# A change to a kernel

A Trainium2 kernel in raw Bass. Each change is traced through the code before it is run; then its result is given, and at the end why.

## The inputs

From the reference program:

~~~python
D_MODEL = 1024
BATCH = 1
SEQ = 256
DEPTH = 1
HEAD_DIM = 64
MIX_WIDTH = D_MODEL
ATTN_HEADS = 6
ATTN_KV_HEADS = 2
ATTN_GROUP = ATTN_HEADS // ATTN_KV_HEADS
ATTN_WIDTH = ATTN_HEADS * HEAD_DIM
ATTN_KV_WIDTH = ATTN_KV_HEADS * HEAD_DIM
WINDOW = 128
BLOCK_Q = 128
N_BUCKETS = 32
MAX_EXACT = N_BUCKETS // 2
MAX_DISTANCE = WINDOW
RWKV_HEADS = 6
RWKV_HEAD_DIM = 64
RWKV_WIDTH = RWKV_HEADS * RWKV_HEAD_DIM
D_DECAY_LORA = 32
D_AAA_LORA = 32
D_MV_LORA = 16
D_GATE_LORA = 64
RWKV_SHIFT_COLS = 3 * RWKV_WIDTH + D_DECAY_LORA + D_AAA_LORA + D_GATE_LORA
MEM_TOKENS = 256
MEM_HEADS = 4
MEM_WIDTH = MIX_WIDTH - ATTN_WIDTH - RWKV_WIDTH
IN_BASE = ATTN_WIDTH + 2 * ATTN_KV_WIDTH + RWKV_SHIFT_COLS + MEM_WIDTH
D_FF = 2816
CONV_WIDTH = 3
EPS = 1e-6
GN_EPS = 64e-5
L2_EPS = 1e-12
MOBA_HEADS = 8
MOBA_HEAD_DIM = 64
MOBA_BLOCK = 256
MOBA_TOPK = 3
MOBA_Q_CHUNK = 64
DIFF_HEADS = 4
DIFF_HEAD_DIM = 64
ATTN_Q_BLOCK = 128
ROPE_THETA = 10000.0
N_GROUPS = 4
EXPERT_TOPK = 2
def setup_inputs(seed=0):
    out = dict(first_inputs(seed))
    for name, value in second_inputs(seed + 1).items():
        if name != "x":
            out[name + "_2"] = value
    return out
def setup_inputs(seed=0):
    import zlib
    import numpy as np
    out = dict(_drawn_inputs(seed))
    spreads = {}
    factors = {'attn_q_norm': 3.748,
     'attn_k_norm': 3.945,
     'attn_sinks': 8.0,
     'rwkv_w2': 2.744,
     'rwkv_k_k': 3.917,
     'rwkv_ln_b': 7.286,
     'mem_norm_g': 5.857,
     'mem_q_norm': 8.0,
     'mem_k_norm': 8.0,
     'conv_b': 3.394,
     'b_ada_2': 3.362,
     'norm1_g_2': 8.0,
     'lambda_q1_2': 8.0,
     'lambda_k1_2': 8.0,
     'lambda_q2_2': 3.106,
     'lambda_k2_2': 7.409,
     'diff_subln_g_2': 8.0,
     'norm2_g_2': 7.447,
     'b_group_2': 8.0,
     'b_expert_2': 22.271,
     'final_g_2': 8.266}
    for name, (base, spread) in spreads.items():
        noise = np.random.default_rng([zlib.crc32(name.encode()), seed]).standard_normal(out[name].shape)
        drawn = base * np.exp(spread * noise) if base else spread * noise
        out[name] = jnp.asarray(drawn.astype(out[name].dtype))
    for name, factor in factors.items():
        out[name] = (out[name] * factor).astype(out[name].dtype)
    return out
~~~

## The kernel

This version passes the check below. Parts that the changes do not touch are left out, as marked.

~~~python
import math
import numpy as np
import concourse.bass as bass
from concourse import mybir
T = 256
D = 1024
NEG = -1.0e30
LAM0 = 0.8 - 0.6 * math.exp(-0.3 * 0)
NSLOT = 32
NE = 32
def const_layout():
    names = [("ident", 128), ("ones", 128), ("cos", 256), ("sin", 256),
# ... lines 13 to 15 left out
    at, off = {}, 0
    for n, w in names:
        at[n] = (off, w)
# ... lines 19 to 21 left out
    at, width = const_layout()
# ... lines 23 to 74 left out
SEMS = ["par", "par1", "par2", "x_io", "mem", "cst", "cst2", "bias", "gb", "rt", "done", "go0", "go1", "go2",
        *[f"ring{i}" for i in range(10)],
        "pc", "par_v", "nsc", "nve", "npe", "nhi", "nlo", "ht1", "ft2", "fs_v", "fs_a",
        "rp", "rp_sb", "shift", "qp", "qk_sb", "sv_sb", "bias_mm", "bias_v", "band", "lam",
        "hs_mm", "hs_v", "hs_r", "rq_mm", "rq", "qn_mm", "qn", "cp", "ada_k", "ada_d", "ada_w", "ada_sum", "ada", "md",
# ... lines 80 to 88 stand in the diff
                                                "dn", "os", "cb", "y")], "first", "f_a", "f_v"]
class Count:
# ... lines 91 to 97 left out
        self.eng, self.seen = eng, {}
    def wait_ge(self, sem, value):
        if self.seen.get(id(sem), 0) < value:
            self.eng.wait_ge(sem, value)
            self.seen[id(sem)] = value
def block_kernel(nc, A, out):
    from contextlib import ExitStack
    F = mybir.dt.float32
    R = mybir.dt.float32r
# ... lines 107 to 110 left out
    MUL, ADD, SUB, MAX, MIN, EQ = ALU.mult, ALU.add, ALU.subtract, ALU.max, ALU.min, ALU.is_equal
    CL, CW = const_layout()
    CA, CT = CL["bo"][0], CL["turn"][0]
    BASE = 16512
    ctx = ExitStack()
    with ctx:
        s = {n: ctx.enter_context(nc.semaphore("s_" + n)) for n in SEMS}
        def sb(name, off, n, dt=F):
            if off + n > 53208:
                raise ValueError(name)
            return nc.alloc_sbuf_tensor_at(name, [128, n], dt, offset=BASE + 4 * off)[:, :]
        def v(ap, n):
            return ap.rearrange("p (n t) -> p n t", n=n)
        def bc(ap, shape):
            return ap.to_broadcast(shape)
        psum_all = ctx.enter_context(nc.psum_tensor("ps", [128, 4096], F))[:, :]
        psum = [psum_all[:, 512 * i:512 * i + 512] for i in range(8)]
        scratch = nc.dram_tensor("bias_scratch", [6, 384], F, kind="Internal")
        RB, P1 = 12288, 31904
# ... lines 130 to 154 left out
        cat = sb("cat", 41264, 2048)
# ... lines 156 to 162 left out
        Zf = sb("zf", 50848, 1536)
# ... lines 164 to 174 left out
        slotr = [sb(f"wr{i}", 4096 * i, 4096, R) for i in range(3)]
# ... lines 176 to 189 left out
        MK = sb("mk", RB, 3072)
        Mrb = sb("mrb", RB + 3072, 1536)
        MBd = sb("mbd", RB + 4608, 768)
        Moff = sb("moff", RB + 5376, 768)
        XZ = sb("xz", RB + 6144, 1536)
        T1 = sb("t1", RB + 7680, 768)
        rhs_b = sb("rhs", RB + 8448, 384)
        sa_b = sb("sa", RB + 8832, 384)
        ysq = sb("ysq", RB + 9216, 384)
        acc67 = sb("acc67", 51376, 1024)
# ... lines 200 to 206 stand in the diff
        Ub = [sb(f"ub{i}", 49328 + 1024 * i, 1024) for i in range(2)]
        xn2 = sb("xn2", 47264, 2048)
# ... lines 209 to 211 left out
        rot = [sb("rot0", 42144, 512), sb("rot1", 49312, 512)]
# ... lines 213 to 215 left out
        om = [sb(f"om{z}", 49824 + 1024 * z, 1024, R) for z in range(2)]
# ... lines 217 to 244 left out
        C = {n: cst[:, o:o + w] for n, (o, w) in CL.items() if o < CA}
# ... lines 246 to 295 left out
        def wcols(ap, c0, n, at=0):
# ... lines 297 to 301 left out
        class Chunk:
            def __init__(self, name, parts, slot_no, before, tok):
                self.name, self.parts, self.slot_no, self.before, self.tok = name, parts, slot_no, before, tok
                self.ap = SLOTS[slot_no]
        SLOTS = slot + more
        chunks, held, counts = {}, {}, [0] * 10
        def place(name, slot_no, *parts):
            counts[slot_no] += 16 * len(parts)
# ... lines 310 to 316 stand in the diff
            return ("ada", i), wcols(w_ada, 512 * i, 512)
        for slot_no, (name, part) in [(0, (("in", 0), wcols(w_in[512:1024, :], 1664, 512, 2048))), (1, (("in", 1), wcols(w_in, 1024, 512))),
# ... lines 319 to 322 left out
            place(name, slot_no, part)
# ... lines 324 to 327 left out
        late = [*[(("up", i), (wcols(w_up, 256 * i, 256), wcols(w_up, 2816 + 256 * i, 256, 2048))) for i in range(11)],
                *[(("down", i), (wcols(w_dn[512 * i:min(512 * i + 512, 2816), :], 0, 1024),)) for i in range(6)],
                *[(("in2", i), (wcols(w_in2, 512 * c, 512),)) for i, c in enumerate(ORD2)],
                (("pm", 0), (wcols(A["w_proj_moba_2"][0, :, :], 0, 1024),)), (("pd", 0), (wcols(A["w_proj_diff_2"][0, :, :], 0, 1024),)),
                *[(("out2", i), (wcols(w_o2, 512 * i, 512),)) for i in range(2)]]
        for i, (name, parts) in enumerate(late):
            if i == 11:
                for n in range(8, 12):
# ... lines 336 to 342 stand in the diff
                    (lambda sl: sl, A["w_down_2"][0, e, :, :].rearrange("(p c) n -> p (c n)", c=4))]
        order = [(e_, z) for e_ in range(NE - 2) for z in range(3)] + [(NE - 2, 0), (NE - 2, 1), (NE - 1, 0), (NE - 1, 1), (NE - 2, 2)]
        RUNS = [(40608, 1024), (45032, 1024), (24576 + o_ + 512, 512), (26880, 512), (46384, 384), (24576 + CL["sin"][0], 640)]
        runs = [sb(f"run{i}", o, n) for i, (o, n) in enumerate(RUNS)]
# ... lines 347 to 351 left out
        def run_columns(a, b):
            got, at = [], 0
            for run, (o, n) in zip(runs, RUNS):
                lo, hi = max(a, at), min(b, at + n)
# ... lines 356 to 377 left out
        def half_w(j):
            k = halves[j][1].shape[1]
            n = halves[j][1].shape[2]
            return [sp_r[j % 3][z][:, 0:k * n].rearrange("p (k n) -> p k n", k=k) for z in range(2)]
# ... lines 382 to 395 left out
        free = {b: [] for b in range(8)}
        kv, ka, kp_ = Count(), Count(), Count()
        def take(q, b):
            for w in free[b]:
                q.wait_ge(*w)
            return psum[b]
        def mm(q, o, l, r, start=True, stop=True):
            return q.eng.matmul(o, l, r, start=start, stop=stop, skip_group_check=True)
# ... lines 404 to 406 left out
        def mm3(q, o, l, r, start, stop):
            mm(q, o, l[0], r[0], start, False)
            mm(q, o, l[0], r[1], False, False)
            return mm(q, o, l[1], r[0], False, stop)
        PAR = [(0, 0, 16), (0, 16, n_first), (1, 0, 128), (2, 0, n_par - 256)]
        def par_pe(q, i, b):
            r, _, n = PAR[i]
# ... lines 414 to 478 left out
        def norm_ve(q, n, src, dst, after=(), hs=(0, 1), order=None):
# ... lines 480 to 494 left out
        def feat_pe(q, n, src, freed, hs=(0, 1)):
            for h in hs:
                for k in range(0, 8, 4):
# ... lines 498 to 505 left out
                    t.then_inc(s["npe"], 1)
                    free[b] = [freed(2 * h + k // 4)]
        def feat_ve(q, n, dst, gcol, sem, parts=None, hs=(0, 1)):
            e = q.eng
            for h in hs:
                for k in range(0, 8, 4):
                    i = 2 * h + k // 4
                    o = v(dst, 8)[:, k:k + 4, 128 * h:128 * h + 128]
                    q.wait_ge(s["npe"], 4 * n + i + 1)
                    e.tensor_tensor(o, v(psum[FB[n][i]], 4), bc(gcol[:, k:k + 4].unsqueeze(2), [128, 4, 128]), MUL).then_inc(s[sem], 1)
# ... lines 516 to 522 stand in the diff
                for k in range(0, 8, 4):
                    i = 2 * h + k // 4
                    sl = (slice(None), slice(k, k + 4), slice(128 * h, 128 * h + 128))
                    q.wait_ge(s[sem], per * (i + 1))
                    q.eng.activation(v(parts[0], 8)[sl], v(src, 8)[sl], ACT.Copy).then_inc(s["nhi"], 1)
# ... lines 528 to 532 left out
        def proj_pe(q, o, w, c0, act_v, ks=range(8)):
# ... lines 534 to 537 left out
        W_HI = {9: 0, 4: 1, 5: 3, 6: 2, ("q", 0): 1, ("q", 1): 5, 0: 4, 1: 0}
# ... lines 539 to 544 left out
        def whole(ch, c0, r=False):
            return (slotr if r else slot)[ch.slot_no].rearrange("p (k n) -> p k n", k=8)[:, :, c0:c0 + 128]
        def w_hi_sc(q, w):
            ch, c0 = w_of(w)
            q.wait_ge(*ch.tok)
# ... lines 550 to 557 left out
            q.eng.activation(v(w_hi[W_HI[w]], 8), whole(ch, c0), ACT.Copy).then_inc(s["nhi"], 1)
        def w_lo_ve(q, w):
            ch, c0 = w_of(w)
            q.wait_ge(s["nhi"], HI_AT[w])
            q.eng.tensor_tensor(whole(ch, c0, True), whole(ch, c0), v(w_hi[W_HI[w]], 8).bitcast(F), SUB).then_inc(s["nlo"], 1)
        def piece(a, i):
            return v(a, 8)[:, 4 * (i % 2):4 * (i % 2) + 4, 128 * (i // 2):128 * (i // 2) + 128]
        def h_hi_sc(q):
            for i in range(4):
                q.wait_ge(s["ht1"], i + 1)
                q.eng.activation(piece(hT_hi, i), piece(hT1, i), ACT.Copy).then_inc(s["nhi"], 1)
        def h_lo_ve(q):
            for i in range(4):
                q.wait_ge(s["nhi"], i + 1)
                q.eng.tensor_tensor(piece(hT_lo, i), piece(hT1, i), piece(hT_hi, i).bitcast(F), SUB).then_inc(s["nlo"], 1)
        def split_pe(q, o, w, ks):
            ch, c0 = w_of(w)
            q.wait_ge(s["nlo"], HI_AT[w])
            hi, lo = v(w_hi[W_HI[w]], 8), whole(ch, c0, True)
# ... lines 577 to 624 left out
        QPAIRS = [(0, 1, ("in", 0), 256, 3), (2, 3, ("in", 3), 0, 1), (4, 5, ("in", 3), 256, 2), (6, 7, ("kv", 0), 0, 0)]
# ... lines 626 to 628 left out
        def qpair_pe(q, n):
            i, _, name, c0, b = QPAIRS[n]
# ... lines 631 to 635 left out
            for z in range(4):
                h = z // 2
                o, ks = psum[b][:, 256 * h:256 * h + 256], range(4 * (z % 2), 4 * (z % 2) + 4)
# ... lines 639 to 643 left out
        def qpair_sc(q, n):
            i, _, _, _, b = QPAIRS[n]
# ... lines 646 to 887 left out
        UNITS = [("mem", pr, blk) for pr in range(2) for blk in range(2)] + [("win", pr, blk) for pr in range(3) for blk in range(2)]
        NA = len(UNITS)
        A1_STEPS = 3 * NA + 6
        catv = v(cat, 8)
# ... lines 892 to 909 left out
        def attn_pe(q, g):
# ... lines 911 to 921 left out
            if u is not None:
                kind, pr, blk, nk, w, P, st = unit1_of(u)
                if kind == "mem":
                    qt, ks = qkv[:, pr, :], [hrow(qkv[:, 6 + pr, :], h) for h in range(2)]
                else:
                    qt, ks = qkv[:, 2 + pr, :], [hrow(qkv[:, 5, :] if (2 * pr + h) // 3 == h else kb, h) for h in range(2)]
# ... lines 928 to 1013 left out
        RKEYS = [("lo", p, i) for p in range(3) for i in range(3)] + [("kk", i) for i in range(3)]
        RKEYS += [("vt", c) for c in range(2)] + [("bt", z) for z in range(2)] + [("bs", i) for i in range(3)]
        RKEYS += [("g", c, i, z) for c in range(2) for i in range(3) for z in range(2)] + [("d", k) for k in range(4)] + [("off", z) for z in range(2)] + [("rhs0",)]
        for lv in range(1, 6):
            RKEYS += [(k, lv, a) for k in "tu" for a in range(2)]
        RKEYS += [("t6", 0), ("t6", 1), ("u6", 0), ("u6", 1), ("sa", 0), ("st",), ("y", 0), ("rhs1",), ("sa", 1), ("tr", 0), ("y", 1), ("tr", 1)]
        RN = {k: n + 1 for n, k in enumerate(RKEYS)}
# ... lines 1021 to 1040 left out
        XZs = XZ.rearrange("p (s z t) -> p s z t", s=12, z=2)
        T1s, MBs, Mos = v(T1, 12), v(MBd, 12), v(Moff, 12)
        Zfs = v(Zf, 12)
        bsv, ggv = v3(bs), v3(gg)
        su_iu = cst[:, CL["SU"][0]:CL["SU"][0] + 256]
        LO, HI = slice(0, 64), slice(64, 128)
# ... lines 1047 to 1053 left out
        def of_block(ap, c):
            return ap.rearrange("p (z c i) t -> p z c i t", z=2, c=2)[:, :, c, :, :]
# ... lines 1056 to 1149 left out
        def bsum_pe(q):
            q.wait_ge(s["r_bs"], 2)
            for i in range(3):
                b = RB_["bs", i]
                mm(q, take(q, b)[:, 0:256], C["bo"], bsv[:, i, :]).then_inc(s["r_mm"], 1)
                free[b] = [(s["r_bs"], 3 + i)]
        def bonus_ve(q):
            e = q.eng
            for i in range(3):
                q.wait_ge(s["r_mm"], RN["bs", 2])
# ... lines 1160 to 1180 left out
        def vt_ve(q):
            e = q.eng
            for c in range(2):
                b = rbank("vt", c)[:, 0:384].rearrange("p (h k) -> p h k", h=6)
                m = vmu[:, 6 * c:6 * c + 6]
                q.wait_ge(s["r_mm"], RN["vt", c])
# ... lines 1187 to 1190 left out
                e.tensor_tensor(VT[:, 384 * c:384 * c + 384].rearrange("p (h k) -> p h k", h=6), b, bc(m.unsqueeze(2), [128, 6, 64]), ADD).then_inc(s["r_T"], 1)
        def bt_sc(q):
            q.wait_ge(s["band"], 3)
            for z, dst in enumerate((BT, KT_)):
                q.wait_ge(s["r_mm"], RN["bt", z])
                q.eng.activation(dst, rbank("bt", z)[:, 0:384], ACT.Copy).then_inc(s["r_bt"], 1)
        def rwkv_gp(q):
            e = q.eng
            def unit(dst, n):
                return e.tensor_copy(v(dst, n), bc(C["Ic"].unsqueeze(1), [128, n, 64]))
# ... lines 1201 to 1207 left out
            q.wait_ge(s["r_bs"], 8)
            e.memset(Mrb, 0.0).then_inc(s["r_z"], 1)
# ... lines 1210 to 1226 stand in the diff
                for i in range(3):
                    n = 3 * c + i
                    bs_ = [take(q, 4 + 2 * (n % 2) + z) for z in range(2)]
                    for k, cols in ((0, slice(0, 128)), (1, slice(128, 384))):
                        for z in range(2):
                            o = slice(64 * z, 64 * z + 64)
# ... lines 1233 to 1260 left out
            q.wait_ge(s["r_m"], 12)
# ... lines 1262 to 1269 left out
            q.wait_ge(s["r_d"], 12)
            for lv in range(1, 6):
                for a in range(2):
                    take(q, 4 + 2 * a)
                    take(q, 5 + 2 * a)
                    if lv > 1:
                        q.wait_ge(s["r_u"], 2 * lv - 3 + a)
# ... lines 1277 to 1298 left out
            q.wait_ge(s["r_of"], 2)
            for c in range(2):
# ... lines 1301 to 1303 left out
                q.wait_ge(s["r_u"], 10)
# ... lines 1305 to 1310 left out
            for c in range(2):
                b = take(q, 6 + c)
                q.wait_ge(s["r_t"], 11 + c)
# ... lines 1314 to 1335 left out
            def solve(c, b):
                for z, i in PAIRS64:
                    t = mm(q, b[:, 64 * (3 * z + i):64 * (3 * z + i) + 64], Zfs[:, slot_of(c, z, i), :], rhs_b[:, 64 * (3 * z + i):64 * (3 * z + i) + 64])
# ... lines 1339 to 1341 left out
            for n, (z, i) in enumerate(PAIRS64):
                o = 64 * z
                mm(q, st[o:o + 64, 64 * i:64 * i + 64], KT_[:, 128 * i + o:128 * i + o + 64], VTv[:, 0, i, o:o + 64], i == 0, False)
# ... lines 1345 to 1351 stand in the diff
            free[6] = [(s["r_sa"], 1)]
            yield
            q.wait_ge(s["r_u"], 12)
# ... lines 1355 to 1361 left out
            q.wait_ge(s["r_sa"], 1)
# ... lines 1363 to 1372 left out
            q.wait_ge(s["r_st"], 3)
# ... lines 1374 to 1377 left out
            q.wait_ge(s["r_rhs"], 3)
# ... lines 1379 to 1384 left out
            over_state(y1_at, (0,), 1, False).then_inc(s["r_ys"], 1)
            yield
            def turn(c, b):
                take(q, b)
                pace(q, b, 2)
                q.wait_ge(s["r_yv"], 4 * c + 4)
# ... lines 1391 to 1396 left out
            q.wait_ge(s["r_ys"], 1)
            over_state(y1_at, (1,), 1, False)
            q.wait_ge(s["r_sa"], 2)
# ... lines 1400 to 1462 left out
        def rwkv_ve(q):
            e = q.eng
            def spread_of(c):
                ss = yss[:, 12 * c:12 * c + 6]
                q.wait_ge(s["r_ya"], 2 * c + 1)
                e.tensor_reduce(ss, ysq.rearrange("p (h k) -> p h k", h=6), AX.X, ADD).then_inc(s["r_yv"], 1)
                q.wait_ge(s["r_yv"], 4 * c + 1)
                e.tensor_scalar(ss, ss, 1.0 / 64, 64e-5, MUL, ADD).then_inc(s["r_yv"], 1)
                q.wait_ge(s["r_yv"], 4 * c + 2)
                e.reciprocal(ss, ss).then_inc(s["r_yv"], 1)
            def norm(c, b):
                o = b[:, 0:384].rearrange("p (h k) -> p h k", h=6)
                q.wait_ge(s["r_ya"], 2 * c + 2)
                e.tensor_tensor(yn[c].rearrange("p (h k) -> p h k", h=6), o, bc(yss[:, 12 * c + 6:12 * c + 12].unsqueeze(2), [128, 6, 64]), MUL).then_inc(s["r_yv"], 1)
            def gate(c, b):
                q.wait_ge(s["r_mm"], RN["tr", c])
                t = slice(128 * c, 128 * c + 128)
                for i in range(3):
                    e.scalar_tensor_tensor(out=bsv[:, i, t], in0=b[:, 128 * i:128 * i + 128], scalar=col("rwkv_ln_w", i), in1=bsv[:, i, t],
                                           op0=MUL, op1=ADD).then_inc(s["r_n"], 1)
                q.wait_ge(s["r_n"], 4 * c + 3)
                q.wait_ge(s["r_lo"], 12)
                e.tensor_tensor(bsv[:, :, t], bsv[:, :, t], ggv[:, :, t], MUL).then_inc(s["r_n"], 1)
            q.wait_ge(s["r_z"], 6)
            for c in range(2):
                for i in range(3):
                    for z in range(2):
                        sl = slot_of(c, z, i)
                        b = psum[4 + 2 * ((3 * c + i) % 2) + z]
                        q.wait_ge(s["r_mm"], RN["g", c, i, z])
                        e.copy_predicated(MK[:, 256 * sl:256 * sl + 256], i32(su_iu), b[:, 128:384])
                        e.copy_predicated(Mrb[:, 128 * sl:128 * sl + 128], i32(C["IU"]), b[:, 0:128]).then_inc(s["r_m"], 1)
                    yield
            for k in range(4):
                b = psum[4 + k][:, 0:384].rearrange("p (s z t) -> p s z t", s=3, z=2)
                sl = slice(3 * k, 3 * k + 3)
                q.wait_ge(s["r_mm"], RN["d", k])
                q.wait_ge(s["r_z"], 7)
                for dst, mask, z in ((MBs[:, sl, :], C["SUc"], 0), (XZs[:, sl, 1, :], C["L1Tc"], 0), (XZs[:, sl, 0, :], C["LMc"][:, 0:64], 1)):
                    e.copy_predicated(dst, bc(i32(mask).unsqueeze(1), [128, 3, 64]), b[:, :, z, :]).then_inc(s["r_d"], 1)
# ... lines 1503 to 1505 left out
            for lv in range(1, 6):
                lm = bc(i32(C["LMc"][:, 64 * lv:64 * lv + 64]).unsqueeze(1).unsqueeze(1), [128, 2, 3, 64])
# ... lines 1508 to 1514 stand in the diff
                yield
                yield
            for c in range(2):
                q.wait_ge(s["r_mm"], RN["t6", c])
                e.tensor_copy(of_block(T1s[HI, :, :], c), psum[4 + c][HI, 0:384].rearrange("p (z i t) -> p z i t", z=2, i=3)).then_inc(s["r_t"], 1)
# ... lines 1520 to 1525 left out
            q.wait_ge(s["r_mm"], RN["st",])
            q.wait_ge(s["r_E"], 13)
            for i in range(3):
                e.tensor_scalar(st_b[:, 64 * i:64 * i + 64], psum[4][:, 64 * i:64 * i + 64], E1v[:, i, 0, 128:129], eM[:, 2 * i + 1:2 * i + 2],
                                MUL, MUL).then_inc(s["r_st"], 1)
# ... lines 1531 to 1539 left out
            yield
            norm(1, psum[7])
# ... lines 1542 to 1568 stand in the diff
            for n, _ in enumerate(qpair_pe(q, 3)):
                if n == 1:
# ... lines 1571 to 1644 left out
        def half_done(j):
            if j == 32:
                return s["dn_mm"], 4
            if j < 53:
                return s["half_mm"], j + 1 if j < 32 else j
            if j < 57:
                return s["mg_mm"], 2 * (j - 53) + 2
            return s["o2_mm"], (1, 2, 3, 5)[j - 57]
        def ksplit(j):
            k = halves[j][1].shape[1]
            return slice(0, k // 2), slice(k // 2, k)
        def split_sc(q, j, pieces=(0, 1)):
            if j >= len(halves):
# ... lines 1658 to 1664 stand in the diff
        def split_ve(q, j, pieces=(0, 1)):
            if j >= len(halves):
                return
            src, w = halves[j][1], half_w(j)
            for z in pieces:
                ks = ksplit(j)[z]
                q.wait_ge(s["hi"], 2 * j + z + 1)
                q.eng.tensor_tensor(w[1][:, ks, :], src[:, ks, :], w[0][:, ks, :].bitcast(F), SUB).then_inc(s["split"], 1)
        def proj3(q, o, w, c0, act_p, k_n, rdy=lambda k: ()):
            for k in range(k_n):
                for sem, n in rdy(k):
                    q.wait_ge(sem, n)
                t = mm3(q, o, [p[:, k, c0:c0 + 128] for p in w], [a[:, k, :] for a in act_p], k == 0, k == k_n - 1)
            return t
# ... lines 1679 to 1684 left out
        def fshift_ve(q, n, dst, gcol, shift, parts=None, hs=(0, 1), between=None):
            for h in hs:
                for z in range(2):
# ... lines 1688 to 1690 left out
                    if z == 0:
                        q.wait_ge(s["npe"], 4 * n + i + 1)
                        for k in range(4):
                            t = q.eng.tensor_scalar(v(dst, 8)[:, k, 128 * h:128 * h + 128], v(psum[FB[n][i]], 4)[:, k, :],
                                                    gcol[:, k:k + 1], shift[:, k:k + 1], MUL, ADD)
# ... lines 1696 to 1702 stand in the diff
                for z in range(2):
                    i = 2 * h + z
                    o = v(dst, 8)[:, 4 * z:4 * z + 4, 128 * h:128 * h + 128]
                    if z == 1:
                        q.wait_ge(s["npe"], 4 * n + i + 1)
# ... lines 1708 to 1712 left out
                    if parts is not None:
                        q.wait_ge(s["fs_a" if z else "fs_v"], 2 * (n - 3) + h + 1)
                        q.eng.activation(v(parts[0], 8)[:, 4 * z:4 * z + 4, 128 * h:128 * h + 128], o, ACT.Copy).then_inc(s["nhi"], 1)
        hp = [v(p, 8) for p in hb]
# ... lines 1717 to 1719 left out
        def up_pe(q):
            for j in range(22):
# ... lines 1722 to 1728 stand in the diff
            e = q.eng
            for i in range(11):
                U, Uc = v(Uz[i % 2], 4), v(Ub[i % 2], 4)
                for z in range(2):
# ... lines 1733 to 1739 stand in the diff
                    q.wait_ge(s["u_ev"], 2 * i + n // 2 + 1)
                    e.activation(Uc[:, n, :], U[:, n, 2:258], ACT.Identity, scale=col("conv_w", 88 + g), bias=col("conv_b", g)).then_inc(s["u_c"], 1)
                q.wait_ge(s["u_v"], 9 * i + 4)
                e.activation(Uc[:, 0:2, :], Uc[:, 0:2, :], ACT.Silu).then_inc(s["u_s"], 1)
                q.wait_ge(s["u_v"], 9 * i + 9)
                e.activation(ap_[0][:, 2 * i:2 * i + 2, :], Uc[:, 0:2, :], ACT.Copy).then_inc(s["a_hi"], 1)
        def up_ve(q):
            e = q.eng
            for i in range(11):
# ... lines 1749 to 1751 left out
                for n, g in enumerate((2 * i, 2 * i + 1, 22 + 2 * i, 23 + 2 * i)):
                    q.wait_ge(s["u_c"], 4 * i + n + 1)
                    e.scalar_tensor_tensor(out=Uc[:, n, :], in0=U[:, n, 1:257], scalar=col("conv_w", 44 + g), in1=Uc[:, n, :], op0=MUL, op1=ADD).then_inc(s["u_v"], 1)
                    q.wait_ge(s["u_v"], 9 * i + 2 * n + 1)
                    e.scalar_tensor_tensor(out=Uc[:, n, :], in0=U[:, n, 0:256], scalar=col("conv_w", g), in1=Uc[:, n, :], op0=MUL, op1=ADD).then_inc(s["u_v"], 1)
                q.wait_ge(s["u_s"], i + 1)
                q.wait_ge(s["u_v"], 9 * i + 8)
                e.tensor_tensor(Uc[:, 0:2, :], Uc[:, 0:2, :], Uc[:, 2:4, :], MUL).then_inc(s["u_v"], 1)
                q.wait_ge(s["a_hi"], i + 1)
                e.tensor_tensor(ap_[1][:, 2 * i:2 * i + 2, :], Uc[:, 0:2, :], ap_[0][:, 2 * i:2 * i + 2, :].bitcast(F), SUB).then_inc(s["a_lo"], 1)
        def ft3(i):
            return s["fs_a" if i % 2 else "fs_v"], i // 2 + 1
        def down_pe(q, between):
            for b in DB:
                take(q, b)
            def part(c, h, z):
# ... lines 1768 to 1772 left out
            for c in range(4):
                q.wait_ge(s["a_lo"], 2 * c + 2)
                for z in range(2):
                    q.wait_ge(s["split"], 2 * (22 + 2 * c + z) + 2)
                    part(c, 0, z)
                    part(c, 1, z).then_inc(s["half_mm"], 1)
            q.wait_ge(s["a_lo"], 11)
            for h in range(2):
                for z in range(2):
                    q.wait_ge(s["split"], 2 * (30 + z) + 2)
                    t = part(4, h, z)
                    if h:
                        t.then_inc(s["half_mm"], 1)
                if h:
                    between()
                q.wait_ge(s["split"], 2 * 32 + 2)
                for z in range(2):
                    part(5, h, z).then_inc(s["dn_mm"], 1)
# ... lines 1791 to 1803 left out
                q.eng.tensor_tensor(o, psum[DB[2 * h + z]], o, ADD).then_inc(s["x_ffn"], 1)
# ... lines 1805 to 1833 left out
        SEQ = [(0, 0), (0, 1), (1, 0), (1, 1), (0, 2), (0, 3), (1, 2), (1, 3)] + [(g // 4, g % 4) for g in range(8, 84)]
# ... lines 1835 to 1850 left out
        def rotate_gp(q, h):
            r, src = ROPES.index(h), q_half(h)
            q.wait_ge(s["q_ev"], h + 1)
            if r > 1:
                q.wait_ge(s["rope"], 3 * r - 3)
            for o, i in ((0, 32), (32, 0), (64, 96), (96, 64)):
                q.eng.dma_start(rot[r % 2][o:o + 32, :], src[i:i + 32, :]).then_inc(s[f"rot{r % 2}"], 16)
        def proj2_pe(q):
            for g in PIECES:
                h, part = SEQ[g]
# ... lines 1861 to 1865 left out
                if h < 20:
                    j, b = 33 + h, psum[p_bank(h)]
                    if part < 2:
# ... lines 1869 to 1875 stand in the diff
                        if ORD2[h // 2] in (2, 5):
                            t = mm3(q, o, [a[:, k, 128 * n:128 * n + 128] for a in hp], [p[:, k, :] for p in w], k == 0, k == 7)
                        else:
                            t = mm3(q, o, [p[:, k, 128 * n:128 * n + 128] for p in w], [a[:, k, :] for a in hp], k == 0, k == 7)
                    if part == 3:
                        t.then_inc(s["half_mm"], 1)
                        free[p_bank(h)] = [(s["q_ev"], h + 1)]
# ... lines 1883 to 1896 left out
                if u is not None:
                    kind, pr, blk, nk, w, P = unit2_of(u)
                    qt, kt = (Qv[0], Qv[1]) if kind == "moba" else (Qv[3], Qv[4])
                    q.wait_ge(s["rope"], 12 if kind == "moba" else 24)
# ... lines 1901 to 1907 left out
                if u is not None:
# ... lines 1909 to 1911 left out
                    q.wait_ge(s["q_ev"], 2 if kind == "moba" else 12)
# ... lines 1913 to 2006 left out
                    e.tensor_tensor(rtv, rtv, sinb, MUL).then_inc(s["rope"], 1)
                    e.tensor_tensor(qv, qv, cosb, MUL).then_inc(s["rope"], 1)
                    q.wait_ge(s["rope"], 3 * r + 2)
                    e.tensor_tensor(qv, qv, rtv, ADD).then_inc(s["rope"], 1)
# ... lines 2011 to 2208 left out
        PARTS = [(0, range(0, 4), 4, 2), (1, range(0, 4), 0, 4), (1, range(4, 6), 1, 6), (0, range(4, 8), 6, 8), (1, range(6, 8), 2, 10)]
        def part_of(n):
            h, ks, b, _ = PARTS[n]
            return v(ht3, 8)[:, ks[0]:ks[-1] + 1, 128 * h:128 * h + 128], v(psum[b], 4)[:, 0:len(ks), :]
        def part_pe(q, n):
            h, ks, b, done = PARTS[n]
# ... lines 2215 to 2364 left out
        def moe_pe(q, table, first):
# ... lines 2366 to 2388 left out
            def gate_up(e_):
# ... lines 2390 to 2394 left out
                split = ("ex", e_, 3) in table
# ... lines 2396 to 2736 left out
        def _(e):
# ... lines 2738 to 2741 left out
            e.dma_start(in_a(chunks["in", 0].ap), in_a_src).then_inc(s["in_a"], 16)
# ... lines 2743 to 2745 left out
            for ch in (chunks[name] for name in names):
# ... lines 2747 to 2755 left out
                if ch.name == ("ex", 3, 0):
                    q.wait_ge(s["nsc"], 20)
                    q.wait_ge(s["rt_v"], LG)
                    free_runs = chunks["ex", 3, 1]
                    for dst, src in free_runs.parts[:-1]:
                        e.dma_start(dst(free_runs.ap), src).then_inc(free_runs.tok[0], 16)
                if ch.name == ("ex", 3, 1):
                    q.wait_ge(s["rt_mm"], 5)
                    for dst, src in ch.parts[-1:]:
                        e.dma_start(dst(ch.ap), src).then_inc(ch.tok[0], 16)
                    continue
# ... lines 2767 to 2773 stand in the diff
                    q.wait_ge(s["ada"], 6)
                    q.wait_ge(s["x_mix"], 10)
                    q.wait_ge(s["rt_mm"], 4)
                    q.wait_ge(s["nsc"], 21)
                elif ch.slot_no == 7:
                    q.wait_ge(s["mg_mm"], 4)
                    q.wait_ge(s["od_lo"], 4)
                if ch.slot_no == 6:
                    for w in ALL2 if ch.name[0] == "ex" else [(s["r_n"], 8), (s["a1_c"], NA)]:
                        q.wait_ge(*w)
                for dst, src in ch.parts:
                    e.dma_start(dst(ch.ap), src).then_inc(ch.tok[0], 16)
# ... lines 2786 to 2792 left out
        def _(e):
# ... lines 2794 to 2827 left out
            band_sc(q)
            bt_sc(q)
# ... lines 2830 to 2842 stand in the diff
            down_sc(q)
            rdy3 = [[(s["x_ffn"], 2)], [(s["x_ffn"], 4)]]
            norm_sc(q, 3, x, rdy3, psum_all[:, 3072:4096], (0,))
            split_sc(q, 33)
            split_sc(q, 34, (0,))
            fshift_sc(q, 3, ht2, mods[:, 0:8], modc[:, 0:8], hb, (0,))
            later_squares_sc(q, 3, x, [(s["x_ffn"], 3), (s["x_ffn"], 4)], psum_all[:, 1024:2048])
            split_sc(q, 34, (1,))
# ... lines 2851 to 2868 left out
        def _(e):
# ... lines 2870 to 2908 left out
            bonus_ve(q)
            first = ada_ve(q, 1)
# ... lines 2911 to 2927 stand in the diff
            late_ada = ada_late_ve(q)
            down_ve(q, late_ada)
            xffn_ve(q, 0)
            norm_ve(q, 3, x, xn2, hs=(0,))
            split_ve(q, 33)
            q.wait_ge(s["md"], 1)
            fshift_ve(q, 3, ht2, mods[:, 0:8], modc[:, 0:8], hb, (0,), lambda: xffn_ve(q, 1))
            split_ve(q, 34, (0,))
# ... lines 2936 to 2955 left out
        def _(e):
# ... lines 2957 to 2962 left out
            q.wait_ge(*chunks["in", 1].tok)
# ... lines 2964 to 2966 left out
            q.wait_ge(s["rp"], 4)
            e.dma_start(gb[0], bc(A["b_ada_2"][:, 2048:3072], [128, 1024])).then_inc(s["gb"], 16)
# ... lines 2969 to 2979 stand in the diff
            for n in range(6, 9):
                ada_late_gp(q, n)
# ... lines 2982 to 2989 left out
        def _(e):
# ... lines 2991 to 3034 left out
            bsum_pe(q)
            for _ in qpair_pe(q, 1):
# ... lines 3037 to 3044 stand in the diff
            for i in range(2):
                adasum_pe(q, i, psum[7][:, 4 * i:4 * i + 4])
# ... lines 3047 to 3079 left out
~~~

## The check

Each version is built for the chip and then run in the instruction-level simulator with its race detector on. The run must end, and the outputs must be finite and agree with the reference within bounds. A version can fail by a data race, a semaphore race, a deadlock, NaN or inf, wrong values, a read of memory that it has not written, or a refusal by the build. The simulator fills memory that was never written with NaN and refuses most reads of bytes that still belong to an earlier tile. The race detector takes semaphore waits and drains, with what follows from them, as order. Queue order serves between TensorE's matmuls and transposes, except in the row-tile case below; on another engine it does not order a compute instruction's write after an earlier compute instruction's read, whatever the distance. It also counts as data races, when nothing orders them, two engines on one PSUM bank and 32-partition quadrant, reads included; two matmuls from different row tiles of one tiling mode into one bank and quadrant; and two Pool instructions in which different Q7 cores both read or both write the same 16 partitions, the cores being counted from each operand's start partition. A wait on an engine's compute instruction covers its earlier compute instructions. Most reads of SBUF or PSUM bytes last written under another tensor's name are refused, padding included.

## Change 1, to the kernel above

~~~diff
--- before.py
+++ after.py
@@ -80,9 +80,9 @@
         *["a1_" + n for n in ("sc", "mx", "e", "n", "tr", "pt", "o", "c")],
         *["t_" + n for n in ("sc", "mx", "e", "n", "tr", "pt", "o", "c", "l")],
         "r_z", "r_mm", "in_a", "r_l2", "r_lo", "r_kk", "r_kp", "r_L", "r_E", "r_AR", "r_bs", "r_T", "r_bt",
-        "r_m", "r_d", "r_of", "r_t", "r_u", "r_i", "r_zf", "r_rhs", "r_sa", "r_st", "r_ys",
-        "r_ya", "r_yv", "r_n", "wo_mm", "x1",
-        "hi", "split", "half_mm", "u_z", "u_ev", "u_c", "u_v", "u_s", "a_hi", "a_lo", "dn_mm", "x_ffn", "q_ev", "rot0", "rot1", "rope",
+        "r_m", "r_d", "r_of", "r_t", "r_u", "gp_fill", "r_rhs", "r_sa", "r_st", "r_ys",
+        "r_ya", "r_yv", "r_n", "wo_hi", "wo_lo", "wo_mm", "x1",
+        "hi", "split", "half_mm", "u_ev", "u_c", "u_v", "u_s", "a_hi", "a_lo", "dn_mm", "x_ffn", "q_ev", "rot0", "rot1", "rope",
         "od_sq", "mg_mm", "mg_v", "mg_hi", "mg_lo", "od_mm", "od_n", "od_hi", "od_lo", "o2_mm", "x_mix",
         "rt_mm", "rt_v", "rt_x", "rt_e", "rt_w",
         *["m_" + n for n in ("P", "g_mm", "xg_v", "xg_a", "pw_v", "pw_t", "pw", "gu", "sg", "hh", "tr", "ht",
@@ -200,7 +200,10 @@
         acc = [sb(f"acc{i}", o, 512) for i, o in enumerate((43568, 52400, 44080, 47264, 47776, 48288))]
         acc += [acc67[:, 0:512], acc67[:, 512:1024]]
         xn1 = sb("xn1", RB + 8192, 2048)
-        sp_r = [[sb(f"sp{i}{z}", RB + 4096 * i + 2048 * z, 2048, R) for z in range(2)] for i in range(3)]
+        SP_AT = (4096, 0, 8192)
+        sp_r = [[sb(f"sp{i}{z}", RB + SP_AT[i] + 2048 * z, 2048, R) for z in range(2)] for i in range(3)]
+        wo_hi0, wo_hi0_7, wo_hi1 = sb("woh0", RB + 4608, 3584, R), sb("woh07", 29088, 512, R), sb("woh1", RB, 4096, R)
+        cat_hi, cat_lo = sb("cath", 49312, 2048, R), sb("catl", 44592, 2048, R)
         hb = [sb(f"hb{z}", P1 + 2048 * z, 2048, R) for z in range(2)]
         ab = [sb(f"ab{z}", 36000 + 5632 * z, 5632, R) for z in range(2)]
         Uz = [sb(f"uz{i}", 47264 + 1032 * i, 1032) for i in range(2)]
@@ -310,7 +313,7 @@
             chunks[name] = Chunk(name, parts, slot_no, held.get(slot_no), (s[f"ring{slot_no}"], counts[slot_no]))
             held[slot_no] = name
         NVEC = 6
-        FIRST_PARTS = 12
+        FIRST_HI, FIRST_LO = 18, 14
         def ada_done(i):
             return (s["ada_d"], 8 * i) if i else (s["ada_k"], 15)
         def ada(i):
@@ -336,7 +339,7 @@
                     chunks["ada", n] = Chunk(("ada", n), [ada_rows(n, a, b) for a, b in ADA_ROWS], 1, held[1], (s["ada_w"], 48 * (n - 7)))
                     held[1] = ("ada", n)
             place(name, (2, 0, 1)[i % 3] if i < 11 else 1 if name == ("out2", 1) else 2 * (i % 2), *parts)
-        EXS = (6, 8, 0, 7, 2, 1, 4, 5, 3, 9)
+        EXS = (6, 8, 0, 7, 2, 1, 3, 5, 4, 9)
         def expert_parts(e):
             return [(lambda sl: v(sl, 8), A["w_gate_2"][0, e, :, :].rearrange("(p k) n -> p k n", p=128)),
                     (lambda sl: v(sl, 8), A["w_up_2"][0, e, :, :].rearrange("(p k) n -> p k n", p=128)),
@@ -516,7 +519,7 @@
                 if parts is not None:
                     for k in range(0, 8, 4):
                         hi, lo = (v(p, 8)[:, k:k + 4, 128 * h:128 * h + 128] for p in parts)
-                        q.wait_ge(s["nhi"], FIRST_PARTS + 4 * (n - 2) + 2 * h + k // 4 + 1)
+                        q.wait_ge(s["nhi"], FIRST_HI + 4 * (n - 2) + 2 * h + k // 4 + 1)
                         e.tensor_tensor(lo, v(dst, 8)[:, k:k + 4, 128 * h:128 * h + 128], hi.bitcast(F), SUB).then_inc(s["nlo"], 1)
         def hi_sc(q, n, src, parts, sem, per, hs=(0, 1)):
             for h in hs:
@@ -1210,17 +1213,17 @@
             e.memset(MBd, 0.0).then_inc(s["r_z"], 1)
             ada_gp(q)
             q.wait_ge(s["r_mm"], RN["off", 1])
-            e.memset(Zf, 0.0).then_inc(s["r_zf"], 1)
+            e.memset(Zf, 0.0).then_inc(s["gp_fill"], 1)
             for lv in range(1, 5):
                 for a in range(2):
                     q.wait_ge(s["r_mm"], RN["u", lv, a])
-                    e.tensor_copy(T1s[:, 6 * a:6 * a + 6, :], bc(C["Ic"].unsqueeze(1), [128, 6, 64])).then_inc(s["r_i"], 1)
+                    e.tensor_copy(T1s[:, 6 * a:6 * a + 6, :], bc(C["Ic"].unsqueeze(1), [128, 6, 64])).then_inc(s["gp_fill"], 1)
             q.wait_ge(s["r_u"], 10)
-            q.wait_ge(s["r_i"], 8)
-            e.tensor_copy(Zfs[LO, :, LO], XZs[LO, :, 1, :]).then_inc(s["r_zf"], 1)
+            q.wait_ge(s["gp_fill"], 9)
+            e.tensor_copy(Zfs[LO, :, LO], XZs[LO, :, 1, :]).then_inc(s["gp_fill"], 1)
             for c in range(2):
-                q.wait_ge(s["r_zf"], 2 + c)
-                e.tensor_copy(of_block(Zfs[HI, :, HI], c), of_block(XZs[HI, :, 1, :], 1 - c)).then_inc(s["r_zf"], 1)
+                q.wait_ge(s["gp_fill"], 10 + c)
+                e.tensor_copy(of_block(Zfs[HI, :, HI], c), of_block(XZs[HI, :, 1, :], 1 - c)).then_inc(s["gp_fill"], 1)
         def rwkv_pe(q):
             q.wait_ge(s["r_AR"], 8)
             for c in range(2):
@@ -1345,7 +1348,7 @@
             y0 = take(q, 5)
             y_values(0, y0)
             yield
-            q.wait_ge(s["r_zf"], 4)
+            q.wait_ge(s["gp_fill"], 12)
             q.wait_ge(s["r_u"], 11)
             q.wait_ge(s["r_rhs"], 1)
             solve(0, take(q, 6))
@@ -1508,7 +1511,7 @@
                 for a in range(2):
                     q.wait_ge(s["r_mm"], RN["t", lv, a])
                     if lv > 1:
-                        q.wait_ge(s["r_i"], 2 * lv - 3 + a)
+                        q.wait_ge(s["gp_fill"], 2 * lv - 2 + a)
                     e.copy_predicated(twin(T1, a).rearrange("p a (s t) -> p a s t", s=3), lm,
                                       twin_banks(a, 192).rearrange("p a (s t) -> p a s t", s=3)).then_inc(s["r_t"], 1)
                     yield
@@ -1542,27 +1545,75 @@
             yield
             gate(1, psum[5])
             yield
-        def wout_pe(q, h):
-            if h == 0:
+        WO = [(0, 1), (0, 0), (1, 0), (1, 1)]
+        def wo_raw(c):
+            return v(chunks["out", c].ap, 8)
+        def wo_hi(c, k):
+            if c == 0 and k == 7:
+                return wo_hi0_7
+            return (v(wo_hi1, 8) if c else v(wo_hi0, 7))[:, k, :]
+        def wo_low(c):
+            return v(slotr[chunks["out", c].slot_no], 8)
+        def wout0_gp(q):
+            e, raw = q.eng, wo_raw(0)
+            q.wait_ge(*chunks["out", 0].tok)
+            q.wait_ge(s["r_mm"], RN["u6", 1])
+            q.wait_ge(s["gp_fill"], 12)
+            for n in range(4):
+                for k in (2 * n, 2 * n + 1):
+                    e.tensor_copy(wo_hi(0, k), raw[:, k, :]).then_inc(s["wo_hi"], 1)
+                for k in (2 * n, 2 * n + 1):
+                    q.wait_ge(s["wo_hi"], k + 1)
+                    e.tensor_tensor(wo_low(0)[:, k, :], raw[:, k, :], wo_hi(0, k).bitcast(F), SUB).then_inc(s["wo_lo"], 1)
+        def wout1_gp(q):
+            e, raw = q.eng, wo_raw(1)
+            q.wait_ge(s["wo_mm"], 1)
+            for k in range(8):
+                q.wait_ge(s["nhi"], 15 + k // 2)
+                e.tensor_tensor(wo_low(1)[:, k, :], raw[:, k, :], wo_hi(1, k).bitcast(F), SUB).then_inc(s["wo_lo"], 1)
+        def wout1_sc(q):
+            q.wait_ge(*chunks["out", 1].tok)
+            q.wait_ge(s["r_mm"], RN["y", 1])
+            for n in range(4):
+                ks = slice(2 * n, 2 * n + 2)
+                q.eng.activation(v(wo_hi1, 8)[:, ks, :], wo_raw(1)[:, ks, :], ACT.Copy).then_inc(s["nhi"], 1)
+        def cat_half(a, h):
+            return v(a, 8)[:, :, 128 * h:128 * h + 128]
+        def cat_sc(q, h):
+            q.wait_ge(s["a1_c"], NA)
+            q.wait_ge(s["r_n"], 4 * h + 4)
+            q.wait_ge(s["r_mm"], RN["y", 1])
+            q.eng.activation(cat_half(cat_hi, h), cat_half(cat, h), ACT.Copy).then_inc(s["nhi"], 1)
+        def cat_ve(q, h):
+            q.wait_ge(s["nhi"], 13 + h)
+            q.eng.tensor_tensor(cat_half(cat_lo, h), cat_half(cat, h), cat_half(cat_hi, h).bitcast(F), SUB).then_inc(s["nlo"], 1)
+        def wout_pe(q, n):
+            h, c = WO[n]
+            b = 2 * h + c
+            if n == 0:
                 q.wait_ge(s["a1_c"], NA)
-            q.wait_ge(s["r_n"], 4 * h + 4)
-            for c in range(2):
-                w = v(chunks["out", c].ap, 8)
-                q.wait_ge(*chunks["out", c].tok)
-                b = 2 * h + c
-                take(q, b)
-                for k in range(8):
-                    t = mm(q, psum[b], catv[:, k, 128 * h:128 * h + 128], w[:, k, :], k == 0, k == 7)
-                    if k % 4 == 3 and k < 7:
-                        yield
-                t.then_inc(s["wo_mm"], 1)
-                free[b] = [(s["x1"], b + 1)]
-                yield
-        def wout_ve(q, h, cs=(0, 1)):
-            for c in cs:
-                o = x[:, h, 512 * c:512 * c + 512]
-                q.wait_ge(s["wo_mm"], 2 * h + c + 1)
-                q.eng.tensor_tensor(o, psum[2 * h + c], o, ADD).then_inc(s["x1"], 1)
+                q.wait_ge(s["r_n"], 4)
+                q.wait_ge(*chunks["out", 1].tok)
+            else:
+                q.wait_ge(s["nlo"], 13 + h)
+            take(q, b)
+            for k in range(8):
+                o = slice(128 * h, 128 * h + 128)
+                if n == 0:
+                    t = mm(q, psum[b], catv[:, k, o], wo_raw(1)[:, k, :], k == 0, k == 7)
+                else:
+                    q.wait_ge(s["wo_lo"], 8 * c + k + 1)
+                    t = mm3(q, psum[b], [v(a, 8)[:, k, o] for a in (cat_hi, cat_lo)], [wo_hi(c, k), wo_low(c)[:, k, :]], k == 0, k == 7)
+                if k == 3:
+                    yield
+            t.then_inc(s["wo_mm"], 1)
+            free[b] = [(s["x1"], n + 1)]
+            yield
+        def wout_ve(q, n):
+            h, c = WO[n]
+            o = x[:, h, 512 * c:512 * c + 512]
+            q.wait_ge(s["wo_mm"], n + 1)
+            q.eng.tensor_tensor(o, psum[2 * h + c], o, ADD).then_inc(s["x1"], 1)
         def beside_pe(q):
             yield from qpair_pe(q, 2)
             rq_pe(q, 1)
@@ -1658,7 +1709,7 @@
                 return
             name, src = halves[j]
             q.wait_ge(*chunks[name].tok)
-            q.wait_ge(*(half_done(j - 3) if j > 2 else (s["npe"], 12) if j == 2 else (s["r_n"], 8)))
+            q.wait_ge(*(half_done(j - 3) if j > 2 else (s["npe"], 12) if j == 2 else (s["wo_mm"], 3 + j)))
             for z in pieces:
                 ks = ksplit(j)[z]
                 q.eng.activation(half_w(j)[0][:, ks, :], src[:, ks, :], ACT.Copy).then_inc(s["hi"], 1)
@@ -1696,7 +1747,7 @@
                         t.then_inc(s["fs_v"], 1)
                     if parts is not None:
                         hi, lo = (v(p, 8)[:, 4 * z:4 * z + 4, 128 * h:128 * h + 128] for p in parts)
-                        q.wait_ge(s["nhi"], FIRST_PARTS + 4 * (n - 2) + i + 1)
+                        q.wait_ge(s["nhi"], FIRST_HI + 4 * (n - 2) + i + 1)
                         q.eng.tensor_tensor(lo, v(dst, 8)[:, 4 * z:4 * z + 4, 128 * h:128 * h + 128], hi.bitcast(F), SUB).then_inc(s["nlo"], 1)
         def fshift_sc(q, n, dst, gcol, shift, parts=None, hs=(0, 1)):
             for h in hs:
@@ -1722,7 +1773,7 @@
                 q.wait_ge(s["split"], 2 * j + 2)
                 b = take(q, UBANK[j])
                 for h in range(2):
-                    t = proj3(q, b[:, 256 * h:256 * h + 256], half_w(j), 128 * h, hp, 8, lambda k: [(s["nlo"], FIRST_PARTS + 3 + k // 4)])
+                    t = proj3(q, b[:, 256 * h:256 * h + 256], half_w(j), 128 * h, hp, 8, lambda k: [(s["nlo"], FIRST_LO + 3 + k // 4)])
                 t.then_inc(s["half_mm"], 1)
                 free[UBANK[j]] = [(s["u_ev"], j + 1)]
         def up_sc(q):
@@ -1733,7 +1784,7 @@
                     j = 2 * i + z
                     split_sc(q, j + 3)
                     q.wait_ge(s["half_mm"], j + 1)
-                    q.wait_ge(s["u_z"], 2)
+                    q.wait_ge(s["gp_fill"], 14)
                     q.wait_ge(s["a_lo"], i - 1)
                     e.activation(U[:, 2 * z:2 * z + 2, 2:258], v(psum[UBANK[j]], 2), ACT.Copy).then_inc(s["u_ev"], 1)
                 for n, g in enumerate((2 * i, 2 * i + 1, 22 + 2 * i, 23 + 2 * i)):
@@ -1869,7 +1920,7 @@
                         q.wait_ge(s["split"], 2 * j + 1 + part)
                     if part == 0:
                         take(q, p_bank(h))
-                    q.wait_ge(s["nlo"], FIRST_PARTS + (5 + part if h < 2 else 8))
+                    q.wait_ge(s["nlo"], FIRST_LO + (5 + part if h < 2 else 8))
                     w, n = half_w(j), part // 2
                     o = b[:, 256 * n:256 * n + 256]
                     for k in range(4 * (part % 2), 4 * (part % 2) + 4):
@@ -2767,7 +2818,7 @@
                 if ch.before is not None:
                     q.wait_ge(*used(ch.before))
                 elif ch.slot_no in (3, 4, 5):
-                    q.wait_ge(s["o2_mm"], {4: 2, 5: 3, 3: 5}[ch.slot_no])
+                    q.wait_ge(s["o2_mm"], {3: 2, 5: 3, 4: 5}[ch.slot_no])
                 elif ch.slot_no == 8:
                     q.wait_ge(*half_done(52))
                 elif ch.slot_no == 9:
@@ -2830,13 +2881,16 @@
             va_sc(q)
             qpair_sc(q, 1)
             weave(rwkv_sc(q), beside_sc(q))
+            cat_sc(q, 0)
+            cat_sc(q, 1)
+            wout1_sc(q)
             rdy2 = [[(s["x1"], 2)], [(s["x1"], 4)]]
             norm_sc(q, 2, x, rdy2, psum_all[:, 2048:3072], (0,))
             split_sc(q, 0)
             hi_sc(q, 2, ht2, hb, "ft2", 1, (0,))
-            split_sc(q, 1)
             later_squares_sc(q, 2, x, [(s["x1"], 3), (s["x1"], 4)], psum_all[:, 2048:3072])
             later_root_sc(q, 2)
+            split_sc(q, 1)
             hi_sc(q, 2, ht2, hb, "ft2", 1, (1,))
             split_sc(q, 2)
             up_sc(q)
@@ -2911,17 +2965,20 @@
             two(first)
             two(first)
             weave(rwkv_ve(q), beside_ve(q, first))
+            cat_ve(q, 0)
+            cat_ve(q, 1)
             for i in (6, 7):
                 for _ in ada_ve(q, i):
                     pass
-                wout_ve(q, 0, (i - 6,))
+                wout_ve(q, i - 6)
             norm_ve(q, 2, x, xn1, hs=(0,))
+            wout_ve(q, 2)
             split_ve(q, 0)
             feat_ve(q, 2, ht2, col("ffn_norm_g", 0, 8), "ft2", hb, (0,))
-            split_ve(q, 1)
-            wout_ve(q, 1)
+            wout_ve(q, 3)
             later_norm_ve(q, 2, x, xn1)
             feat_ve(q, 2, ht2, col("ffn_norm_g", 0, 8), "ft2", hb, (1,))
+            split_ve(q, 1)
             mods_ve(q)
             split_ve(q, 2)
             up_ve(q)
@@ -2969,11 +3026,13 @@
             for j in range(4):
                 e.dma_start(gq[32 * j:32 * j + 32, :], bc(A["b_ada_2"][:, 5120 + 256 * j:5376 + 256 * j], [32, 256])).then_inc(s["gb"], 16)
             rwkv_gp(q)
+            wout0_gp(q)
+            wout1_gp(q)
             q.wait_ge(s["npe"], 12)
             q.wait_ge(s["ada_sum"], 6)
-            q.wait_ge(s["r_zf"], 4)
+            q.wait_ge(s["gp_fill"], 12)
             for u in Uz:
-                e.memset(v(u, 4)[:, :, 0:2], 0.0).then_inc(s["u_z"], 1)
+                e.memset(v(u, 4)[:, :, 0:2], 0.0).then_inc(s["gp_fill"], 1)
             for n in range(6):
                 ada_late_gp(q, n)
             rotate_gp(q, 2)
@@ -3037,8 +3096,12 @@
                 pass
             weave(rwkv_pe(q), beside_pe(q))
             ft2 = (lambda i: (s["ft2"], i + 1))
-            for n, _ in enumerate(wout_pe(q, 1)):
-                if n == 1:
+            for _ in wout_pe(q, 1):
+                pass
+            for _ in wout_pe(q, 2):
+                pass
+            for n, _ in enumerate(wout_pe(q, 3)):
+                if n == 0:
                     feat_pe(q, 2, xn1, ft2, hs=(0,))
             take(q, 6)
             take(q, 7)
~~~

### Trace

1. The diff, hunk by hunk.
- SEMS: `r_i`, `r_zf`, `u_z` merge into `gp_fill`; `wo_hi`, `wo_lo` are added.
- `sp_r` is permuted by `SP_AT`; new float32r buffers `woh0`, `woh07`, `woh1`, `cath`, `catl`.
- `FIRST_PARTS` 12 becomes `FIRST_HI` 18 and `FIRST_LO` 14, used in `feat_ve`, `fshift_ve`, `up_pe`, `proj2_pe`.
- `EXS` swaps slots 3 and 4, and so does the `o2_mm` table of the load loop.
- `rwkv_gp`, `rwkv_pe`, `rwkv_ve`, `up_sc` and the `Uz` memsets renumber their waits on `gp_fill`.
- `wout_pe` and `wout_ve` take one (h, c) of `WO` per call; new `wout0_gp`, `wout1_gp`, `wout1_sc`, `cat_sc`, `cat_ve`; banks 1, 0, 2, 3.
- `split_sc` for j 0 and 1 waits on `wo_mm` 3 + j in place of `r_n` 8.
- The scalar, vector, Pool and TensorE programs get the new calls and a new order.

2. `gp_fill` counts. The `Zf` memset gives 1, the eight `T1s` copies 2 to 9, the `Zfs` copies 10 to 12, the `Uz` memsets 13 and 14. The vector wait `2 * lv - 2 + a` is 2 at lv 2, a 0, and 9 at lv 5, a 1, which are the copies for (1, 0) and (4, 1). Can a later increment meet such a wait? Copies (lv, 0) and (lv, 1) sit back to back on Pool, as do the memset and the first copy, and the check lets a wait on an engine's instruction cover its earlier ones. One engine increments the semaphore, so each value names one instruction. 12 and 14 match their old meanings.

3. `nhi` and `nlo`. From base 12, scalar order gives `cat_sc` 13 and 14, `wout1_sc` 15 to 18, then `hi_sc` from 19, which is `FIRST_HI + 1`. `wout1_gp` waits `15 + k // 2`: 15 for k 0, 18 for k 7. `cat_ve` gives `nlo` 13 and 14, hence `FIRST_LO` 14. `wo_lo` runs 1 to 8 for c 0 and 9 to 16 for c 1, matching `8 * c + k + 1`. All counts agree.

4. Addresses, in words, RB = 12288. `woh1` is 12288 to 16384, over `MK` (to 15360) and part of `Mrb`. `woh0` is 16896 to 20480, over `MBd`, `Moff`, `XZ` (18432 to 19968) and most of `T1` (19968 to 20736). `xn1` starts at 20480, so it does not overlap `woh0`. `sp0` is 16384 to 20480, `sp1` 12288 to 16384, `sp2` from 20480. `cath` is 49312 to 51360, over `Zf` (50848 to 52384) and ending below `acc67` at 51376. `catl` is 44592 to 46640. All are under 53208.

5. Does `wout0_gp` overwrite RWKV tiles still in use? It waits `RN["u6", 1]` and `gp_fill` 12. The second wait covers Pool's own reads of `XZs`. The first covers every TensorE read up to u6. ScalarE's writes into `XZ` through `r_u` 10 are waited for in `rwkv_gp`; the `r_t` 11 and 12 writes into `T1s` are covered by `q.wait_ge(s["r_t"], 11 + c)` ahead of the u6 matmuls. The destinations of `r_u` 11 and 12 are in lines left out. After u6, `solve` reads `Zfs` and `rhs_b` (from 20736), outside `woh0`. The earlier owner of 29088 (`woh07`) is not printed.

6. Pool against Pool. The check's partition rule counts two unordered Pool instructions only where different cores both read or both write the same 16 partitions. The new copies and subtractions all start at partition 0, so core k keeps partitions 16k to 16k+15. The `HI` copies of `rwkv_gp` read `XZ` from partition 64, and `gp_fill` 12 orders them first. Each subtraction of `wout0_gp` waits `wo_hi` k + 1 for its copy, and that wait also covers the copy's read of `raw[:, k, :]`, which the subtraction overwrites in place. The Trainium skill, "GPSIMD Engine Reference", warns that consecutive Pool instructions are no barrier between cores; these waits supply the order.

7. `cat_sc` and `wout1_sc`. `cath` over `Zf`: the last `solve` precedes ("y", 1) in `RKEYS`, and `cat_sc` waits `RN["y", 1]`. `woh1` over `MK` and `Mrb` has the same wait; only ("tr", 1) follows, which turns `yn`. `cat` is complete after `a1_c` NA and `r_n` 4h + 4, the conditions the old `wout_pe` used. If that `r_n` count marks the product in `bsv`, the relation of `bsv` to `cat` lies in left-out lines, as does the earlier owner of `catl`'s range.

8. In-place low part of chunk ("out", 1). Raw readers are matmul group n = 0 and `wout1_sc`. `wout1_gp` waits `wo_mm` 1 for the first and `nhi` 15 + k // 2 for the second, row by row. After the write under the name `wr`, only `wo_low(1)` reads those bytes. `slotr` has three entries, so both out chunks must lie in slots 0 to 2; the placement is left out. `late` starts at slot 2 with slots 0 and 1 next, behind `used(ch.before)`, whose table is left out too. If ("out", 0) is released at `wo_mm` 3 and ("out", 1) at 4, the new order `WO` meets that exactly: the last uses are n = 2 for c 0 and n = 3 for c 1. In the old order the last uses were also 3 and 4.

9. `sp` reuse. `split_sc(0)` writes over `woh0` after `wo_mm` 3, its last reader being n = 2. `split_sc(1)` writes over `woh1` after `wo_mm` 4. The vector low halves follow through `hi`. `cath` and `catl` are later overwritten by `Ub`, `Uz` and `ab` among others, these three behind `half_mm` or `npe` 12, which come after group 3 on TensorE.

10. Deadlock. `wout_pe(q, 0)` is issued in left-out lines, since the printed program starts at 1 both before and after. With the new signature it emits n = 0 only, waiting `a1_c`, `r_n` 4 and a load, none of them new. n = 1 needs `nlo` 13: `cat_sc(0)` needs ("y", 1) from the earlier weave. n = 3 needs `wo_lo` 9 to 12, from Pool after `wo_mm` 1 and `nhi` up to 16, all available. `feat_pe` h 0 in mid-group needs `norm_ve` h 0, which needs `x1` 2 from groups 0 and 1. On vector, `wout_ve(2)` needs `wo_mm` 3, `split_ve(0)` needs `split_sc(0)`, which follows `norm_sc` h 0; `feat_ve` needs `feat_pe` and `hi_sc`, and `wout_ve(3)` comes after. `split_sc(1)` now stands after `later_root_sc`, so `wo_mm` 4 blocks nothing it needs. `x1` 1 and 2 remain half 0, 3 and 4 half 1. No cycle forms.

11. PSUM and operands. Each group opens with `start` at k 0 in its own bank, behind `take`. `wout_ve` reads after `wo_mm` n + 1, and `free[b]` holds `x1` n + 1. If `FB[2]` gave half 0 bank 3, `feat_pe` would break into the open group; the old code also called it while banks 2 and 3 were unread, and `FB` is left out. Pool touches SBUF only. Pool writing a float32r output is new, and the Trainium skill does not say whether the build accepts it. `mm3` drops only lo × lo.

12. Slots 3 and 4 swap consistently in `EXS` and in the `o2_mm` table: position 6 waits 2, position 8 waits 5, as by position before. Which tiles underlie those slots is not printed, so a late reader there cannot be excluded.

13. Weighing. No printed line gives a certain fault. Possible ones, in order met: a build refusal of Pool's float32r writes, an overlap of `woh07` or `catl` with an unprinted tile, and the slot swap. The riskiest visible access is the in-place write of `wo_low(1)`, closed by `q.wait_ge(s["wo_mm"], 1)` and the `nhi` waits. The forecast is a pass.

Verdict before the run: it passes the check (chance of passing: 62 in 100).

### Result

The version passed the check. It also gave the right result on a Trainium2 chip.

## Why change 1 passed

A near version failed with a data race:

~~~text
RaceCondition: Serialization hazard (Pool instruction with Q7 core 0 reading SBUF partitions 64-79 then Pool instruction with Q7 core 4 reading SBUF partitions 64-79): the earlier instruction is Pool instruction #62 and engine Pool is only synchronized with Pool instructions through #61 when the current instruction issues; two Q7 cores both reading, or both writing, the same 16 SBUF partitions at the same time can corrupt data and hang the Pool engine (seen on trn2 hardware). Make the Pool engine wait for the earlier instruction's completion before it issues the current one.
Earlier instruction:
[cut]
~~~

From that version to this one:

~~~diff
--- before.py
+++ after.py
@@ -1559,4 +1559,5 @@
             q.wait_ge(*chunks["out", 0].tok)
             q.wait_ge(s["r_mm"], RN["u6", 1])
+            q.wait_ge(s["gp_fill"], 12)
             for n in range(4):
                 for k in (2 * n, 2 * n + 1):
~~~

The riskiest place is the start of the new `wout0_gp`, which follows `rwkv_gp` on Pool. The last copies of `rwkv_gp` read `of_block(XZs[HI, :, 1, :], 1 - c)`, an operand starting at partition 64. The check counts cores from each operand's start partition, so core 0 reads partitions 64-79 there. The first copy of `wout0_gp` reads `raw[:, k, :]` from partition 0, so core 4 reads 64-79.

The deciding rule comes from the message: two Q7 cores must not both read, or both write, the same 16 partitions unordered. The Trainium skill, "GPSIMD Engine Reference", says consecutive Pool instructions are no barrier between cores. The message states the read-against-read rule, and so does the check above.

In the near version Pool was ordered only through #61. That is likely the c = 0 copy, the c = 1 copy being #62; the message does not name the pair. The wait on `RN["u6", 1]` does not cover that copy, because TensorE waits for `gp_fill` 12 only later, before `solve`. The added `q.wait_ge(s["gp_fill"], 12)` names the last copy: 1 memset, 8 `T1s` copies, 3 `Zfs` copies. It also keeps the `woh0` writes (words 16896 to 20480) behind Pool's reads of `XZ`. Before the change, `q.wait_ge(s["r_zf"], 4)` protected the `Uz` memsets. The near version on a chip: not run.

The trace in hindsight. Step 6 decided it: it named the `HI` copies starting at partition 64 and closed them with `gp_fill` 12, the line the near version lacked. Step 10 miscounts: group n = 3 needs `wo_lo` 9 to 16 and `nhi` up to 18, while its 9 to 12 and 16 reach only the yield at k 3. Its conclusion stands, because `wout1_gp` waits for nothing beyond `wo_mm` 1 and `nhi` 18, which `wout1_sc` gives before group 3 is needed.

Several steps rested on left-out lines: 5 (targets of `r_u` 11 and 12, owner of 29088), 7 (`bsv` to `cat`, `catl`'s range), 8 (slots and `used` values of the out chunks), 10 (the `wout_pe(q, 0)` call), 11 (`FB`) and 12 (tiles under slots 3 and 4). Step 11 also leaned on the old code's order. The result settles that the build accepts Pool's float32r outputs and that the race detector reported no race at those places; the chip run gave the right result.

To carry over. When a change appends a Pool instruction whose operands start at partition 0 after Pool instructions whose operands start at another partition such as 64, and different Q7 cores would both read or both write the same 16 partitions, check that a wait that covers the last of those earlier instructions, or an explicit drain, orders Pool after it, even if the two only read and touch different tensors.
